# A change to a kernel

A Trainium2 kernel in Tile for eight cores. Each change is traced through the code before it is run; then its result is given, and at the end why.

## The inputs

From the reference program:

~~~python
D_MODEL = 1024
BATCH = 1
SEQ = 512
DEPTH = 2
CTX_LEN = 256
GRID_W = 64
DEEPNORM_ALPHA = (2.0 * DEPTH) ** 0.25
DEEPNORM_BETA = (8.0 * DEPTH) ** -0.25
LN_EPS = 1e-6
SSD_HEAD_DIM = 64
D_SSD = D_MODEL
SSD_HEADS = D_SSD // SSD_HEAD_DIM
SSD_GROUPS = 4
SSD_HPG = SSD_HEADS // SSD_GROUPS
SSD_STATE = 128
SSD_CHUNK = 128
CONV_W = 5
CONV_CH = D_SSD + 2 * SSD_GROUPS * SSD_STATE
POOL_GROUPS = 4
POOL_CH = D_MODEL // 8
POOL_WINDOWS = (2, 4, 8, 16)
POOL_OUT = D_MODEL // POOL_GROUPS
PEER_HEADS = 8
N_KEYS = 128
N_EXPERTS = N_KEYS * N_KEYS
PEER_TOPK = 16
PEER_QDIM = 256
D_HALF = PEER_QDIM // 2
PEER_BLOCK = 128
COL_B = D_SSD
COL_C = COL_B + SSD_GROUPS * SSD_STATE
COL_DTF = COL_C + SSD_GROUPS * SSD_STATE
COL_DTB = COL_DTF + SSD_HEADS
SCAN_COLS = COL_DTB + SSD_HEADS
COL_Z = SCAN_COLS
COL_POOL = COL_Z + D_SSD
COL_GP = COL_POOL + POOL_GROUPS * POOL_CH
COL_GS = COL_GP + D_MODEL
W_IN_COLS = COL_GS + D_MODEL
~~~

The reference program's inputs, by name, type and shape, before any split over the cores:

~~~text
x: bfloat16 [1, 512, 1024]
c: bfloat16 [1, 1024]
ctx: bfloat16 [1, 256, 1024]
c_ctx: bfloat16 [1024]
w_mod: bfloat16 [2, 1024, 6144]
b_mod: bfloat16 [2, 6144]
w_in: bfloat16 [2, 1024, 5664]
conv_w: bfloat16 [2, 5, 2048]
conv_b: bfloat16 [2, 2048]
a_log: bfloat16 [2, 2, 16]
dt_bias: bfloat16 [2, 2, 16]
d_skip: bfloat16 [2, 16]
ssd_norm_g: bfloat16 [2, 1024]
w_ssd_out: bfloat16 [2, 1024, 1024]
pool_w: bfloat16 [2, 4, 128, 256]
pool_scale: bfloat16 [2, 1024]
w_o: bfloat16 [2, 1024, 1024]
ln_g: bfloat16 [2, 2, 1024]
ln_b: bfloat16 [2, 2, 1024]
w_q: bfloat16 [2, 1024, 2048]
sub_keys: bfloat16 [2, 8, 2, 128, 128]
u_tab: bfloat16 [2, 16384, 1024]
v_tab: bfloat16 [2, 16384, 1024]
~~~

## The kernel

This version passes the check below. Parts that the changes do not touch are left out, as marked.

~~~python
import numpy as np
from contextlib import ExitStack, nullcontext
from concourse import mybir
import concourse.bass as bass
BF = mybir.dt.bfloat16
F16 = mybir.dt.float16
F32 = mybir.dt.float32
U16 = mybir.dt.uint16
A = mybir.AluOpType
AF = mybir.ActivationFunctionType
AX = mybir.AxisListType
GROUPS = [list(range(8))]
ALPHA = (2.0 * 2) ** 0.25
EPS = 1e-6
WINDOWS = (2, 4, 8, 16)
LN2 = 0.6931471805599453
def input_shard_spec():
    a = ("core_a", "core_b", "hbm")
    return {
        "x": (None, a, None),
        "ctx": (None, a, None),
        "w_mod": (None, None, a),
# ... lines 23 to 35 left out
def _box_counts(L, w):
    lo, hi = w // 2, w - 1 - w // 2
    t = np.arange(L)
    d = t[:, None] - t[None, :]
    m = ((d >= -lo) & (d <= hi)).astype(np.float64)
    return m, m.sum(0)
# ... lines 42 to 58 left out
    def __init__(self, name, T):
        self.hn = None
        self.name, self.T, self.NT, self.n = name, T, T // 128, T // 8
def kernel(tc, ins, outs):
    nc = tc.nc
    with ExitStack() as es:
        es.enter_context(nc.allow_non_contiguous_dma(reason="parameter loads"))
        es.enter_context(nc.allow_low_precision(reason="bf16 inputs"))
        es.enter_context(tc.block(name="body", schedule_with_timeline_sim=True))
        Kernel(tc, ins, outs, es).run()
class Kernel:
    def __init__(self, tc, ins, outs, es):
        self.tc, self.nc, self.ins, self.outs = tc, tc.nc, ins, outs
        self.sb = es.enter_context(tc.tile_pool(name="sb", bufs=1))
        self.psp = es.enter_context(tc.tile_pool(name="psp", bufs=4, space=bass.MemoryType.PSUM))
        self.uid = 0
        self.last = False
    def t(self, shape, dt, tag, bufs=1):
        self.uid += 1
        return self.sb.tile(shape, dt, name=f"{tag}_{self.uid}", tag=tag, bufs=bufs)
    def ps(self, shape, dt=F32, tag="sm"):
        self.uid += 1
        return self.psp.tile(shape, dt, name=f"ps{tag}_{self.uid}", tag=tag, bufs=2 if tag == "g" else 3)
    def xch(self, out, in_, pat, mode, stream=None):
        with self.tc.collective(replica_groups=GROUPS, shared_outs=[out], sems=1, stream=stream) as cc:
            inc = cc.remote_dma_broadcast_einops(out, in_, remote_sem=cc.sems[0], **{mode: pat})
            cc.wait_inc(cc.sems[0], inc, acquire=[out])
    def consts(self):
        nc, t = self.nc, self.t
        io = t([128, 128], F32, "io")
        nc.gpsimd.iota(io[:], pattern=[[1, 128]], base=0, channel_multiplier=0, allow_small_or_imprecise_dtypes=True)
        pi = t([128, 1], F32, "pi")
        nc.gpsimd.iota(pi[:], pattern=[[0, 1]], base=0, channel_multiplier=1, allow_small_or_imprecise_dtypes=True)
        self.ident = t([128, 128], BF, "ident")
        nc.vector.tensor_scalar(self.ident[:], io[:], pi[:, 0:1], None, A.is_equal)
# ... lines 94 to 98 left out
        for d, op in ((0, A.is_ge), (1, A.is_le)):
            tr = t([128, 128], F32, f"tri{d}")
            nc.vector.tensor_scalar(tr[:], io[:], pi[:, 0:1], None, op)
            self.tri.append(tr)
        self.neg2 = t([128, 2, 128], BF, "neg2")
        for j in range(2):
            nc.vector.tensor_scalar(self.neg2[:, j, :], io[:], pi[:, 0:1], -1e30, (A.is_lt, A.is_gt)[j], A.mult)
        self.identw = t([128, 128], F16, "identw")
        nc.vector.tensor_copy(self.identw[:], self.ident[:])
        self.ones = t([128, 128], F32, "ones")
# ... lines 109 to 123 left out
    def consts_late(self):
        self.iorep = self.t([128, 128, 16], BF, "iorep")
        self.nc.gpsimd.tensor_copy(self.iorep[:], self.iob[:].unsqueeze(2).to_broadcast([128, 128, 16]))
# ... lines 127 to 142 left out
    def load_cond(self, l):
        nc, ins, t = self.nc, self.ins, self.t
        W = t([128, 8, 768], BF, "ga")
        src = ins["w_mod"][l].rearrange("(k p) c -> p k c", p=128)
        for q in range(4):
            nc.sync.dma_start(out=W[:, 2 * q : 2 * q + 2, :], in_=src[:, 2 * q : 2 * q + 2, :])
        R = t([22, 128], BF, "rowc")
        eng = nc.scalar if l == 0 else nc.sync
        eng.dma_start(out=R[0:8, :], in_=ins["c"][0].rearrange("(k p) -> k p", p=128))
        eng.dma_start(out=R[8:16, :], in_=ins["c_ctx"].rearrange("(k p) -> k p", p=128))
        eng.dma_start(out=R[16:22, :], in_=ins["b_mod"][l].rearrange("(j p) -> j p", p=128))
        return dict(wmod=W, rowc=R)
    def load_small(self, l, P):
        nc, ins, t = self.nc, self.ins, self.t
        eng = nc.scalar if l == 0 else nc.sync
        R = t([52, 128], BF, "rows")
# ... lines 159 to 175 left out
        P.update(rows=R, dskb=dsk, cbr=cbr)
    def prep_small(self, l, P):
        nc, t = self.nc, self.t
        R = P["rows"]
        nc.vector.tensor_scalar(P["cbr"][:], P["cbr"][:], 0.5, None, A.mult)
        pt = self.ps([128, 49], BF)
# ... lines 182 to 200 left out
        P.update(par=par, hd=hdf, dsk=dskf, ps5=ps5, diag=dg)
    def mods(self, l, P):
        nc, t = self.nc, self.t
        W, R = P["wmod"], P["rowc"]
        pt = self.ps([128, 22], BF)
        nc.tensor.transpose(pt[:], R[:], self.ident[0:22, 0:22])
        pc = t([128, 22], F32, "parc")
        nc.vector.tensor_copy(pc[:], pt[:])
        sc = t([128, 8, 2], F16, f"silc{l}")
        cv = pc[:, 0:16].rearrange("p (s k) -> p k s", s=2)
        th = t([128, 8, 2], F32, "thc")
        nc.scalar.activation(th[:], cv, AF.Tanh, scale=0.5)
        nc.vector.tensor_scalar(th[:], th[:], 0.5, 0.5, A.mult, A.add)
        nc.vector.tensor_tensor(sc[:], th[:], cv, A.mult)
        pm = self.ps([128, 6, 2])
        for j in range(6):
            for k in range(8):
                nc.tensor.matmul(pm[:, j, :], lhsT=W[:, k, 128 * j : 128 * j + 128], rhs=sc[:, k, :], start=k == 0, stop=k == 7)
        mine = t([128, 6, 2], F32, f"modm{l}")
        nc.vector.tensor_tensor(mine[:], pm[:], pc[:, 16:22].unsqueeze(2).to_broadcast([128, 6, 2]), A.add)
        mod = t([128, 8, 6, 2], F32, f"mod{l}")
        self.xch(mod[:], mine[:], "R p j s -> S p R j s", "repeat")
        mv = mod[:].rearrange("p r j s -> p (r j) s")
        m = t([128, 2, 6, 8], F32, f"modv{l}")
        for s in range(2):
            nc.vector.tensor_copy(m[:, s], mv[:, :, s].rearrange("p (m k) -> p m k", k=8))
        for q in (1, 4):
            nc.vector.tensor_scalar(m[:, :, q, :], m[:, :, q, :], 1.0, None, A.add)
        P["mod"], P["mine"] = m, mine
    def fold(self, P, Pn, i, si, tag):
        nc = self.nc
        par, m = P["par"], Pn["mod"]
        s, h = (4, 3) if i == 0 else (1, 0)
        f = self.t([128, 2, 8], F32, tag)
        nc.vector.tensor_tensor(f[:, 0, :], par[:, 17 + 8 * i : 25 + 8 * i], m[:, si, s, :], A.mult)
        nc.vector.tensor_tensor(f[:, 1, :], par[:, 33 + 8 * i : 41 + 8 * i], m[:, si, s, :], A.mult)
        nc.vector.tensor_tensor(f[:, 1, :], f[:, 1, :], m[:, si, h, :], A.add)
        return f
    def load_layer(self, l, P, between=None):
        nc, ins, t = self.nc, self.ins, self.t
        W = ins["w_in"][l].rearrange("(k p) c -> p k c", p=128)
        wa = t([128, 8, 512], BF, "gac" if l == 0 else "sa_x")
        wb = t([128, 8, 256], BF, "wgt")
        pd = t([128, 8, 132], BF, "wpd")
        pid, g = self.pid, self.grp
        offs = [pid * 128, g * 128 + 1024, g * 128 + 1536, pid * 128 + 2080, pid * 128 + 3616, pid * 128 + 4640]
        def wa_(i):
            nc.sync.dma_start(out=wa[:, :, 128 * i : 128 * i + 128], in_=W[:, :, bass.ds(offs[i], 128)])
        nc.sync.dma_start(out=pd[:, :, 0:128], in_=W[:, :, bass.ds(g * 128 + 3104, 128)])
        nc.sync.dma_start(out=pd[:, :, 128:130], in_=W[:, :, bass.ds(pid * 2 + 2048, 2)])
        nc.sync.dma_start(out=pd[:, :, 130:132], in_=W[:, :, bass.ds(pid * 2 + 2064, 2)])
        wa_(0)
        if l == 0:
            between()
        with self.tc.issue_after(self.held.ins):
            wa_(1)
            wa_(2)
            wa_(3)
            for i in (4, 5):
                nc.sync.dma_start(out=wb[:, :, 128 * i - 512 : 128 * i - 384], in_=W[:, :, bass.ds(offs[i], 128)])
        P["win"], P["wgt"], P["wpd"] = wa, wb, pd
    def load_late(self, l, P):
        nc, ins, t = self.nc, self.ins, self.t
        ws = t([128, 8, 128], BF, "wssd")
        nc.sync.dma_start(out=ws[:], in_=ins["w_ssd_out"][l].rearrange("(k p) c -> p k c", p=128))
        pw = t([128, 128], BF, "poolw")
        nc.sync.dma_start(out=pw[:], in_=ins["pool_w"][l, 0])
        wo = []
        for q in range(4):
            wq_ = t([128, 8, 256], BF, "Gr%d" % q)
            nc.sync.dma_start(out=wq_[:], in_=ins["w_o"][l].rearrange("(k p) c -> p k c", p=128)[:, :, 256 * q : 256 * q + 256])
            wo.append(wq_)
        wq = t([128, 8, 256], BF, "wq")
        nc.sync.dma_start(out=wq[:], in_=ins["w_q"][l].rearrange("(k p) c -> p k c", p=128))
        sk = t([128, 2, 128], BF, "xb", bufs=2)
        nc.sync.dma_start(out=sk[:], in_=ins["sub_keys"][l, 0].rearrange("t k d -> k t d"))
        P.update(wssd=ws, poolw=pw, wo=wo, wq=wq)
        pt = self.ps([128, 2, 128], BF)
        for h in range(2):
            nc.tensor.transpose(pt[:, h, :], sk[:, h, :], self.ident[:])
        skT = t([128, 2, 128], BF, "skT")
        nc.vector.tensor_copy(skT[:], pt[:])
        P["skT"] = skT
    def load_u0(self, P, l=0):
        P["u0"] = self.t([128, 8, 1024], BF, "ga")
        src = self.ins["u_tab"][l].rearrange("(e p) d -> p e d", p=128)
        for q in range(4):
            self.nc.sync.dma_start(out=P["u0"][:, 2 * q : 2 * q + 2, :], in_=src[:, 2 * q : 2 * q + 2, :])
    def load_tabs(self, l, P, part=range(8), act=False):
        nc, ins, t = self.nc, self.ins, self.t
        uT = P["uT"] if "uT" in P else t([128, 8, 2048], BF, "uT")
        usrc = ins["u_tab"][l].rearrange("(e p) d -> p e d", p=128)
        for q in part:
            if "u0" in P and q < 4:
                ur = P["u0"][:, 2 * q : 2 * q + 2, :]
            else:
                ur = t([128, 2, 1024], BF, "gch", bufs=2)
                nc.sync.dma_start(out=ur[:], in_=usrc[:, 2 * q : 2 * q + 2, :])
            for e in range(2):
                pt = self.ps([128, 8, 128], BF, tag="g")
                for k in range(8):
                    nc.tensor.transpose(pt[:, k, :], ur[:, e, 128 * k : 128 * k + 128], self.ident[:])
                ee = 2 * q + e
                if ee % 2 or act:
                    nc.scalar.copy(uT[:, :, 128 * ee : 128 * ee + 128], pt[:])
                else:
                    nc.vector.tensor_copy(uT[:, :, 128 * ee : 128 * ee + 128], pt[:])
        P["uT"], P["l"] = uT, l
    def load_x(self, S):
        nc, t = self.nc, self.t
        src = self.ins["x" if S.name == "x" else "ctx"][0]
        xr = t([S.n, 1024], BF, "r" if S.name == "x" else "y2")
        nc.scalar.dma_start(out=xr[:], in_=src)
        pt = self.ps([128, 8, S.n], BF)
        for k in range(8):
            nc.tensor.transpose(pt[:, k, :], xr[:, 128 * k : 128 * k + 128], self.ident[0 : S.n, 0 : S.n])
        xs = t([128, 8, S.n], BF, "hs" if S.name == "x" else "mr")
        nc.vector.tensor_copy(xs[:], pt[:])
        S.res = t([128, 8, S.n], F32, "res_" + S.name)
        nc.vector.tensor_copy(S.res[:], pt[:])
        return xs
    def send_x(self, S, xs):
        S.xall = self.t([128, 8, 8, S.n], BF, "sa_" + S.name)
        self.xch(S.xall[:], xs[:], "R p k t -> S p k R t", "repeat", S.stream)
    def first_h(self, S, P):
        nc = self.nc
        m = P["mod"]
        si = 0 if S.name == "x" else 1
        S.h = self.t([128, 8, S.T], F16, "h_" + S.name)
        for k in range(8):
            src = S.xall[:, k].rearrange("p r t -> p (r t)")
            if k % 2:
                nc.scalar.activation(S.h[:, k, :], src, AF.Identity, scale=m[:, si, 1, k : k + 1], bias=m[:, si, 0, k : k + 1])
            else:
                nc.vector.tensor_scalar(S.h[:, k, :], src, m[:, si, 1, k : k + 1], m[:, si, 0, k : k + 1], A.mult, A.add)
    def gemm(self, S, W, c0):
        pt = self.ps([128, S.T], tag="mm")
        for k in range(8):
            self.nc.tensor.matmul(pt[:], lhsT=W[:, k, c0 : c0 + 128], rhs=S.h[:, k, :], start=k == 0, stop=k == 7)
        return pt
    def gemm2(self, S, W, c0, tag="mm"):
        pt = self.ps([128, S.T], tag=tag)
        pv = pt[:].rearrange("p (r t) -> p r t", r=8)
        hv = S.h[:].rearrange("p k (r t) -> p k r t", r=8)
        for off in range(0, S.n, 32):
            for k in range(8):
                self.nc.tensor.matmul(pv[:, :, off : off + 32], lhsT=W[:, k, c0 : c0 + 128], rhs=hv[:, k, :, off : off + 32], start=k == 0, stop=k == 7, skip_group_check=True)
        return pt
    def front(self, S, P, full):
        ni = 3 if full else 2
        S.cv = []
        split = S.h is S.hn and S.T == 512
        if not split:
            self.tok(S, P, full)
            with self.tc.issue_after(self.mark_dve.ins) if S.h is S.hn else nullcontext():
                self.dts(S, P)
        pt = [self.gemm2(S, P["win"], 0), self.gemm2(S, P["win"], 128)] if split else [self.gemm(S, P["win"], 0), self.gemm(S, P["win"], 128)]
        if split:
            pt.append(self.gemm2(S, P["win"], 256, "sm"))
            self.tok(S, P, full)
            self.dts(S, P)
        for i in range(ni):
            self.conv(S, P, i, pt[i])
            if i == 0 and full and not split:
                pt.append(self.gemm(S, P["win"], 256))
    def tok(self, S, P, full):
        nc, t = self.nc, self.t
        NT = S.NT
        S.u = t([128, NT, 128], BF, "u_" + S.name) if full else None
        S.dt = t([128, 4, NT], F32, "dt_" + S.name)
        c0 = 0 if full else 128
        for i in range(NT):
            pt = self.ps([128, 132 - c0])
            for k in range(8):
                nc.tensor.matmul(pt[:], lhsT=S.h[:, k, 128 * i : 128 * i + 128], rhs=P["wpd"][:, k, c0:132], start=k == 0, stop=k == 7)
            if full:
                nc.scalar.copy(S.u[:, i, :], pt[:, 0:128])
            nc.vector.tensor_tensor(S.dt[:, :, i], pt[:, 128 - c0 : 132 - c0], P["hd"][:, 0], A.add)
    def conv(self, S, P, i, pt):
        nc, t, T = self.nc, self.t, S.T
        pp = t([128, T + 4], BF, "pp")
        nc.gpsimd.memset(pp[:, 0:2], 0.0)
        nc.gpsimd.memset(pp[:, T + 2 : T + 4], 0.0)
        nc.vector.tensor_copy(pp[:, 2 : T + 2], pt[:])
        pc = self.ps([128, T], tag="mm")
        for tap in range(5):
            nc.tensor.matmul(pc[:], lhsT=P["diag"][:, 5 * i + tap, :], rhs=pp[:, tap : tap + T], start=tap == 0, stop=False)
        nc.tensor.matmul(pc[:], lhsT=P["cbr"][:, i, :], rhs=self.ones1[0:1, 0:1].to_broadcast([1, T]), start=False, stop=True)
        o = t([128, T], BF, f"cv{i}_" + S.name)
        th = t([128, T], F32, "th", bufs=2)
        nc.scalar.activation(th[:], pc[:], AF.Tanh)
        nc.vector.scalar_tensor_tensor(o[:], th[:], 1.0, pc[:], A.add, A.mult)
        S.cv.append(o)
    def gates(self, S, P):
        nc, t = self.nc, self.t
        T = S.T
        pt = self.gemm(S, P["win"], 384)
        S.sz = t([128, T], BF, "sz_" + S.name)
        th = t([128, T], F32, "th", bufs=2)
        nc.scalar.activation(th[:], pt[:], AF.Tanh, scale=0.5)
        nc.vector.scalar_tensor_tensor(S.sz[:], th[:], 1.0, pt[:], A.add, A.mult)
    def merge_gates(self, S, P):
        nc, t = self.nc, self.t
        T = S.T
        S.gates = []
        for i in range(2):
            with self.tc.issue_after(self.mark_pr.ins) if i and T == 512 else nullcontext():
                pt = self.gemm(S, P["wgt"], 128 * i)
            o = t([128, T], BF, f"sg{i}_" + S.name)
            nc.scalar.activation(o[:], pt[:], AF.Tanh, scale=0.5)
            S.gates.append(o)
    def dts(self, S, P):
        nc, t, NT = self.nc, self.t, S.NT
        na = t([128, 4, NT], F32, "na")
        nc.vector.scalar_tensor_tensor(na[:], S.dt[:], -1.0, S.dt[:], A.mult, A.min)
        nc.scalar.activation(na[:], na[:], AF.Exp)
        nc.scalar.activation(na[:], na[:], AF.Ln, bias=1.0)
        nc.vector.scalar_tensor_tensor(S.dt[:], S.dt[:], 0.0, na[:], A.max, A.add)
        S.dta = t([128, 4, NT], F32, "dta_" + S.name)
        nc.vector.tensor_tensor(S.dta[:], S.dt[:], P["hd"][:, 1].unsqueeze(2).to_broadcast([128, 4, NT]), A.mult)
    def ssd(self, S, P, full, init):
        self.ssd_pre(S)
        self.ssd_states(S, full)
        self.ssd_rec(S, full, init)
        if full:
            self.ssd_dec(S)
            self.gates(S, P)
    def ssd_pre(self, S):
        nc, t = self.nc, self.t
        T, NT, nm = S.T, S.NT, S.name
        pa = self.ps([128, 2, 4, NT])
        for d in range(2):
            nc.tensor.matmul(pa[:, 0, 2 * d : 2 * d + 2, :], lhsT=self.tri[d][:], rhs=S.dta[:, 2 * d : 2 * d + 2, :], start=True, stop=True)
        nc.tensor.matmul(pa[:, 1], lhsT=self.ones[:], rhs=S.dta[:], start=True, stop=True)
        nac = S.nac = t([128, 4, NT], F32, "nac_" + nm)
        nc.vector.tensor_scalar(nac[:], pa[:, 0], -1.0, None, A.mult)
        co = S.co = t([128, 4, NT], F32, "co_" + nm)
        nc.vector.tensor_tensor(co[:], pa[:, 1], nac[:], A.add)
        nc.scalar.activation(co[:], co[:], AF.Exp)
        nc.vector.tensor_tensor(co[:], co[:], S.dt[:], A.mult)
        cd = S.cd = t([128, 4, NT], F32, "cd_" + nm)
        nc.scalar.activation(cd[:], pa[:, 1], AF.Exp)
    def ssd_states(self, S, full):
        nc, t = self.nc, self.t
        T, NT, nm = S.T, S.NT, S.name
        xT, BT = S.cv[0], S.cv[1]
        co = S.co
        S.xdt, S.st = xdt, st = [None] * NT, [None] * NT
        S.order = order = range(NT) if NT == 2 else (0, 3, 1, 2)
        for c in order:
            sl = slice(128 * c, 128 * c + 128)
            pt = self.ps([128, 2, 128], BF)
            nc.tensor.transpose(pt[:, 0, :], xT[:, sl], self.ident[:])
            nc.tensor.transpose(pt[:, 1, :], BT[:, sl], self.ident[:])
            xb = t([128, 2, 128], BF, "xb", bufs=2)
            nc.vector.tensor_copy(xb[:], pt[:])
            xv = xb[:, 0, :].rearrange("s (h p) -> s h p", h=2).unsqueeze(1).to_broadcast([128, 2, 2, 64])
            sv = lambda z: z[:, :, c].rearrange("s (d h) -> s d h", d=2).unsqueeze(3).to_broadcast([128, 2, 2, 64])
            xs = t([128, 4, 64], BF, "xst")
            nc.vector.tensor_tensor(xs[:].rearrange("s (d h) p -> s d h p", d=2), xv, sv(co), A.mult)
            pst = self.ps([128, 4, 64])
            nc.tensor.matmul(pst[:], lhsT=xb[:, 1, :], rhs=xs[:], start=True, stop=True)
            stt = t([128, 4, 64], F32, "st", bufs=4)
            nc.vector.tensor_copy(stt[:], pst[:])
            st[c] = stt
            if full:
                xd = t([128, 4, 64], BF, "xdt", bufs=4)
                nc.gpsimd.tensor_tensor(xd[:].rearrange("s (d h) p -> s d h p", d=2), xv, sv(S.dt), A.mult)
                xdt[c] = xd
    def ssd_rec(self, S, full, init):
        nc, t = self.nc, self.t
        NT, nm, cd, st = S.NT, S.name, S.cd, S.st
        h = t([128, 4, 64], F32, "hst_" + nm)
        if init is None:
            nc.gpsimd.memset(h[:], 0.0)
        else:
            nc.gpsimd.tensor_copy(h[:], init[:])
        S.hin = hin = t([128, NT, 4, 64], BF, "hin") if full else None
        for i in range(NT):
            for d, eng in enumerate((nc.gpsimd, nc.gpsimd)):
                c = i if d == 0 else NT - 1 - i
                hs = h[:, 2 * d : 2 * d + 2, :]
                if full:
                    nc.scalar.copy(hin[:, c, 2 * d : 2 * d + 2, :], hs)
                    if i == NT - 1 and init is not None:
                        continue
                eng.tensor_tensor(hs, hs, cd[:, 2 * d : 2 * d + 2, c].unsqueeze(2).to_broadcast([128, 2, 64]), A.mult)
                eng.tensor_tensor(hs, hs, st[c][:, 2 * d : 2 * d + 2, :], A.add)
        S.hfin = h
    def ssd_states_all(self, S, full):
        nc, t = self.nc, self.t
        NT, co = S.NT, S.co
        S.order = range(NT)
        pt = self.ps([128, NT, 2, 128], BF)
        for c in range(NT):
            for i in range(2):
                nc.tensor.transpose(pt[:, c, i, :], S.cv[i][:, 128 * c : 128 * c + 128], self.ident[:])
        S.xdt, S.st = [], []
        for g in range(NT // 2):
            c2 = slice(2 * g, 2 * g + 2)
            xb = t([128, 2, 2, 128], BF, "st", bufs=4)
            nc.vector.tensor_copy(xb[:], pt[:, c2])
            xs = t([128, 2, 4, 64], BF, "st", bufs=4)
            pst = self.ps([128, 2, 4, 64], tag="mm" if full else "sm")
            for c in range(2):
                xv = xb[:, c, 0, :].rearrange("s (h p) -> s h p", h=2).unsqueeze(1).to_broadcast([128, 2, 2, 64])
                sv = lambda z: z[:, :, 2 * g + c].rearrange("s (d h) -> s d h", d=2).unsqueeze(3).to_broadcast([128, 2, 2, 64])
                nc.vector.tensor_tensor(xs[:, c].rearrange("s (d h) p -> s d h p", d=2), xv, sv(co), A.mult)
                nc.tensor.matmul(pst[:, c], lhsT=xb[:, c, 1, :], rhs=xs[:, c], start=True, stop=True)
                S.st.append(pst[:, c])
                if full:
                    xd = t([128, 4, 64], BF, "xdt", bufs=4)
                    nc.gpsimd.tensor_tensor(xd[:].rearrange("s (d h) p -> s d h p", d=2), xv, sv(S.dt), A.mult)
                    S.xdt.append(xd)
    def ssd_scan0(self, S):
        nc = self.nc
        h = S.hfin = self.t([128, 4, 64], F32, "hst_" + S.name)
        for d in range(2):
            hs, sl = h[:, 2 * d : 2 * d + 2, :], slice(2 * d, 2 * d + 2)
            nc.vector.tensor_tensor(hs, S.st[d][:, sl], S.cd[:, sl, 1 - d].unsqueeze(2).to_broadcast([128, 2, 64]), A.mult)
            nc.vector.tensor_tensor(hs, hs, S.st[1 - d][:, sl], A.add)
    def ssd_scan(self, S, init):
        nc, t, NT = self.nc, self.t, S.NT
        S.hin = hin = t([128, NT, 4, 64], BF, "hin")
# ... lines 525 to 534 left out
    def ssd_dec(self, S):
# ... lines 536 to 540 left out
        for c in S.order:
            sl = slice(128 * c, 128 * c + 128)
            pe = self.ps([128, 4, 128], tag="g")
            for j in range(4):
                nc.tensor.matmul(pe[:, j, :], lhsT=S.dta[:, j, c : c + 1].to_broadcast([128, 128]), rhs=self.tri[j // 2][:], start=j == 0, stop=False, skip_group_check=True)
            E = t([128, 4, 128], BF, "E", bufs=2)
            nc.scalar.activation(E[:], pe[:], AF.Exp)
            cs = Ct[:, c]
            nc.vector.tensor_tensor(cs, S.cv[2][:, sl].unsqueeze(1).to_broadcast([128, 4, 128]), E[:], A.mult)
            Cs[c] = cs
            nc.tensor.matmul(pe[:].rearrange("p (d h) l -> p d h l", d=2), lhsT=self.ident[:], rhs=self.neg2[:].unsqueeze(2).to_broadcast([128, 2, 2, 128]), start=False, stop=True, skip_group_check=True)
            dec = t([128, 4, 128], BF, "dec", bufs=2)
            for j in range(4):
                nc.scalar.activation(dec[:, j, :], pe[:, j, :], AF.Exp, bias=nac[:, j, c : c + 1])
            pcb = self.ps([128, 128])
            nc.tensor.matmul(pcb[:], lhsT=BT[:, sl], rhs=S.cv[2][:, sl], start=True, stop=True)
            cb = t([128, 128], BF, "cb", bufs=2)
            nc.vector.tensor_copy(cb[:], pcb[:])
# ... lines 559 to 561 left out
        S.W, S.Cs = W, Cs
    def ssd_out(self, S, P):
# ... lines 564 to 566 left out
        xdt, W, Cs, hin = S.xdt, S.W, S.Cs, S.hin
        py = self.ps([128, T], tag="mm")
        for c in range(NT):
            for hd in range(2):
# ... lines 571 to 575 left out
        S.yg = S.sz
# ... lines 577 to 580 left out
        for c in range(NT):
            self.mark_pr = nc.tensor.matmul(pr[:, c : c + 1], lhsT=sq[:, 128 * c : 128 * c + 128], rhs=self.ones1[:], start=True, stop=True)
        col = t([128, NT], F32, "col")
        nc.vector.tensor_copy(col[:], pr[:])
        cols = t([128, 8, NT], F32, "cols_" + nm)
        self.xch(cols[:], col[:], "R p c -> S p R c", "repeat", S.stream)
        S.cols = cols
    def ssd_norm(self, S, P):
        nc, t = self.nc, self.t
        T, NT, nm = S.T, S.NT, S.name
        cols = S.cols
        csel = t([128, NT, 8], F32, "csel")
        nc.vector.tensor_tensor(csel[:], cols[:].rearrange("p r c -> p c r"), self.sel[:].unsqueeze(1).to_broadcast([128, NT, 8]), A.mult)
        ss = t([128, NT], F32, "ss")
        nc.vector.tensor_reduce(ss[:], csel[:], AX.X, A.add)
        nc.vector.tensor_scalar(ss[:], ss[:], 1.0 / 256, EPS, A.mult, A.add)
        r = t([128, NT], F32, "rry")
        nc.gpsimd.tensor_tensor(r[:], ss[:], self.mhalf[:, 0:1].to_broadcast([128, NT]), A.pow)
        rs = t([128, 2, NT], BF, "rsp")
        nc.vector.tensor_copy(rs[:, 0, :], r[:])
        nc.vector.tensor_tensor(rs[:, 1, :], r[:], rs[:, 0, :], A.subtract)
        S.rs = rs
    def ssd_norm2(self, S, P):
        nc, t = self.nc, self.t
        T, NT, nm, rs = S.T, S.NT, S.name, S.rs
        pb = self.ps([128, T])
        for c in range(NT):
            for q in range(2):
                self.mark_pb = nc.tensor.matmul(pb[:, 128 * c : 128 * c + 128], lhsT=rs[:, q, c : c + 1].to_broadcast([128, 128]), rhs=self.ident[:], start=q == 0, stop=q == 1)
        yn = t([128, T], BF, "tb", bufs=2)
        self.mark_yn = nc.vector.scalar_tensor_tensor(yn[:], S.yg[:], P["par"][:, 15:16], pb[:], A.mult, A.mult)
        S.yall = t([128, 8, T], BF, "sa_" + nm)
        S.yn = yn
        self.xch(S.yall[:], yn[:], "R p t -> S p R t", "repeat", S.stream)
    def warm(self, src, n):
        pt = self.ps([128, 512], tag="mm")
        for _ in range(n):
            self.nc.tensor.matmul(pt[:, 0 : src.shape[-1]], lhsT=self.identw[:] if src.dtype == F16 else self.ident[:], rhs=src, start=True, stop=True)
    def pool(self, S, P):
        nc, t = self.nc, self.t
        T, NT, nm = S.T, S.NT, S.name
        self.merge_gates(S, P)
        mask = t([128, NT, T], BF, "vt", bufs=2)
        nc.sync.dma_start(out=mask[:], in_=S.dm[bass.ds(self.grp, 1)].rearrange("a (i p) t -> p (a i) t", p=128))
        icnt = t([128, T], F32, "r")
        nc.sync.dma_start(out=icnt[:], in_=S.di[bass.ds(self.grp, 1)].rearrange("a b t -> (a b) t").broadcast_to([128, T]))
        pm = self.ps([128, T], tag="mm")
        for i in range(NT):
            nc.tensor.matmul(pm[:], lhsT=S.u[:, i, :], rhs=mask[:, i, :], start=i == 0, stop=i == NT - 1)
        mx = t([128, T], BF, "tb", bufs=2)
        nc.vector.tensor_tensor(mx[:], pm[:], icnt[:], A.mult)
        pp = self.ps([128, T], tag="mm")
        nc.tensor.matmul(pp[:], lhsT=P["poolw"][:], rhs=mx[:], start=True, stop=True)
        S.gp = S.gates[0]
        nc.vector.tensor_scalar(S.gates[0][:], S.gates[0][:], 1.0, P["ps5"][:, 0:1], A.add, A.mult)
        nc.vector.tensor_tensor(S.gp[:], pp[:], S.gates[0][:], A.mult)
    def ln_in(self, S, v, part, ps, gate, res, nk):
        nc, n = self.nc, v.shape[-1]
        if part == 0:
            self.vq = self.t([128, 8, 2, n], BF, "y2")
        k = slice(part * nk, part * nk + nk)
        nc.vector.tensor_tensor(v[:, k], ps, gate[:, k].unsqueeze(2).to_broadcast([128, nk, n]), A.mult)
        nc.vector.scalar_tensor_tensor(v[:, k], res[:, k], ALPHA, v[:, k], A.mult, A.add)
        nc.vector.tensor_copy(self.vq[:, k, 0, :], v[:, k])
        self.mark_act = nc.scalar.activation(self.vq[:, k, 1, :], v[:, k], AF.Square)
    def layer_norm(self, S, v, i, P, f, off, n, out, send=None):
# ... lines 647 to 649 left out
        for k in range(8):
            nc.tensor.matmul(pst[:], lhsT=self.onesb[:], rhs=vq[:, k], start=k == 0, stop=k == 7)
        if self.last and out is not None:
            self.warm(vq[:, 0:4].rearrange("p k a t -> p (k a t)"), 29)
        mu = t([128, n], F32, "mu")
# ... lines 655 to 681 left out
    def tail(self, S, P):
        nc, t = self.nc, self.t
        T, n, nm = S.T, S.n, S.name
        si = S.si
        py = self.ps([128, T], tag="mm")
        for k in range(8):
            self.mark_wssd = nc.tensor.matmul(py[:], lhsT=P["wssd"][:, k, :], rhs=S.yall[:, k, :], start=k == 0, stop=k == 7)
# ... lines 689 to 696 left out
        S.mr = mr
    def tail2(self, S, P):
        nc, t = self.nc, self.t
        T, n, nm = S.T, S.n, S.name
        si, mr = S.si, S.mr
        m = P["mod"]
        v = t([128, 8, n], F32, "v")
        for q in range(2):
            pm = self.ps([128, 4, n], tag="mm")
            for i in range(4):
                o = 4 * q + i
                for k in range(8):
                    nc.tensor.matmul(pm[:, i, :], lhsT=P["wo"][o // 2][:, k, 128 * (o % 2) : 128 * (o % 2) + 128], rhs=mr[:, k, :], start=k == 0, stop=k == 7)
            self.ln_in(S, v, q, pm[:], m[:, si, 2, :], S.res, 4)
        if self.last:
            self.warm(mr[:].rearrange("p k t -> p (k t)"), 6)
        h2 = t([128, 8, n], F16, "hs")
        S.h = t([128, 8, T], F16, "h_" + nm)
        hv = S.h[:].rearrange("p k (r t) -> p k r t", r=8)
        self.layer_norm(S, v, 0, P, self.fold(P, P, 0, si, f"f0{nm}"), 0, n, h2, lambda: self.xch(hv, h2[:], "R p k t -> S p k R t", "repeat", S.stream))
    def peer_topk(self, S, off, P):
        nc, t = self.nc, self.t
        n, T, NT = 32, 256, 2
        hv = S.h[:].rearrange("p k (r t) -> p k r t", r=8)[:, :, :, off : off + n]
        qT = t([128, 2, T], F16, "pp")
        for h in range(2):
            pt = self.ps([128, T], tag="mm")
            for k in range(8):
                nc.tensor.matmul(pt[:].rearrange("p (r t) -> p r t", r=8), lhsT=P["wq"][:, k, 128 * h : 128 * h + 128], rhs=hv[:, k], start=k == 0, stop=k == 7)
            nc.scalar.copy(qT[:, h, :], pt[:])
        top = t([128, NT, 16], F32, "top", bufs=2)
        L = t([128, NT, 3, 16], BF, "L", bufs=2)
        for i in range(NT):
            pt = self.ps([128, 2, 128])
            for h in range(2):
                nc.tensor.matmul(pt[:, h, :], lhsT=qT[:, h, 128 * i : 128 * i + 128], rhs=P["skT"][:, h, :], start=True, stop=True)
            sc = t([128, 2, 128], F32, "st", bufs=4)
            nc.scalar.copy(sc[:], pt[:])
# ... lines 735 to 772 left out
        nc.vector.scalar_tensor_tensor(ex[:], ex[:], 1.0, ed[:], A.add, A.mult)
        sm = t([128, NT], F32, "smx")
        nc.vector.tensor_reduce(sm[:], ex[:], AX.X, A.add)
        nc.vector.reciprocal(sm[:], sm[:])
        nc.vector.tensor_tensor(L[:, :, 2, :], ex[:], sm[:].unsqueeze(2).to_broadcast([128, NT, 16]), A.mult)
        return L
    def peer_send(self, L, stream):
        nc, t = self.nc, self.t
        n, T, NT = 32, 256, 2
        LT = t([16, 3, T], BF, "hin")
        for i in range(NT):
            pt = self.ps([16, 3, 128], BF)
            for q in range(3):
                self.mark_send = nc.tensor.transpose(pt[:, q, :], L[:, i, q, :], self.ident[:])
            nc.scalar.copy(LT[:, :, 128 * i : 128 * i + 128], pt[:])
        Lk = t([128, 3, n], BF, "Lk", bufs=3)
        self.xch(Lk[:], LT[:], "R s c (S t) -> S (R s) c t", "rearrange", stream)
        return Lk
    def peer_build(self, Lk, stream):
        nc, t = self.nc, self.t
        Gs_, self.marks_g = [], []
        for b in range(2):
# ... lines 795 to 797 left out
            for q in range(2):
                o = t([128, 128, 16], BF, f"oh{q}")
                nc.vector.tensor_tensor(o[:], self.iorep[:], Lk[:, q, sl].unsqueeze(1).to_broadcast([128, 128, 16]), A.is_equal)
                oh.append(o)
            nc.vector.tensor_tensor(oh[0][:], oh[0][:], Lk[:, 2, sl].unsqueeze(1).to_broadcast([128, 128, 16]), A.mult)
            for q in range(4):
                pg = self.ps([128, 4, 128], tag="g")
                for z in range(4):
                    tt = 4 * q + z
                    self.mark_g = nc.tensor.matmul(pg[:, z, :], lhsT=oh[1][:, :, tt], rhs=oh[0][:, :, tt], start=True, stop=True)
                dst = Gs[:, :, 4 * q : 4 * q + 4]
                src = pg[:].rearrange("p t i -> p i t")
                nc.scalar.copy(dst, src)
            self.marks_g.append(self.mark_g)
            G = t([128, 8, 16, 16], BF, "Gr%d" % ((self.gi + b) % 4))
            Gs_.append(G)
            self.xch(G[:], Gs[:].rearrange("p (s i) t -> p s i t", s=8), "R p S i t -> S p R i t", "rearrange", stream)
        self.gi += 2
        return Gs_
    def peer_act(self, S, P, after={}, after_ex={}):
        nc, t = self.nc, self.t
        T, nm = S.T, S.name
        S.ga = t([128, 16, T], BF, "ga" if nm == "x" else "gac")
        ins = ex = None
        for e in range(16):
            ins = after.get(e, ins)
            ex = after_ex.get(e, ex)
            with self.tc.issue_after(ins.ins) if ins is not None else nullcontext():
                pt = self.gemm(S, P["uT"], 128 * e)
            with self.tc.issue_after(ex.ins) if ex is not None else nullcontext():
                nc.scalar.activation(S.ga[:, e, :], pt[:], AF.Gelu_apprx_tanh)
    def peer_mask(self, S, off, G):
        nc = self.nc
        gv = S.ga[:].rearrange("p e (r t) -> p e r t", r=8)
        for eh in range(4):
            es = slice(4 * eh, 4 * eh + 4)
            for b in range(2):
                w = gv[:, es, :, off + 16 * b : off + 16 * b + 16]
                nc.vector.tensor_tensor(w, w, G[b][:, :, es, :].rearrange("p r e t -> p e r t"), A.mult)
    def vload(self, l, q, vt=None):
        if vt is None:
            vt = self.t([128, 16, 256], BF, "vt", bufs=2)[:]
        ins = self.nc.sync.dma_start(out=vt, in_=self.ins["v_tab"][l].rearrange("(e p) d -> p e d", p=128)[:, :, 256 * q : 256 * q + 256])
        return vt, ins
    def hold(self, src, dt):
        return self.nc.sync.dma_start(out=self.t([128, 1], dt, "hold2")[:], in_=src)
    def vrest(self, l):
        w = self.t([128, 2, 16, 256], BF, "uT")
        return [self.vload(l, 2 + q, w[:, q])[0] for q in range(2)]
    def peer_out(self, S, off, n, P, nextP, v, pre=None):
        nc, t = self.nc, self.t
        nm, T = S.name, 8 * n
        si = S.si
        po = t([128, 8, T], BF, "h_c" if nm == "c" else "gac")
        gv = S.ga[:].rearrange("p e (r t) -> p e r t", r=8)[:, :, :, off : off + n]
        pov = po[:].rearrange("p d (s t) -> p d s t", s=8)
        pr = t([128, 2, 8, 4, n] if off else [128, 8, 8, n], BF, "sa_c")
        for d in range(8):
            if d == 2 and pre is not None:
                with self.tc.issue_after(mark.ins):
                    pre()
            vt = v[d // 2]
            pt = self.ps([128, T], tag="mm")
            for e in range(16):
                mark = nc.tensor.matmul(pt[:].rearrange("p (r t) -> p r t", r=8), lhsT=vt[:, e, 128 * (d % 2) : 128 * (d % 2) + 128], rhs=gv[:, e], start=e == 0, stop=e == 15)
            if d % 2:
                nc.vector.tensor_copy(po[:, d, :], pt[:])
            else:
                nc.scalar.copy(po[:, d, :], pt[:])
            if off and d % 4 == 3:
                dd = slice(d - 3, d + 1)
                self.xch(pr[:, d // 4], pov[:, dd], "R p d S t -> S p R d t", "rearrange", "a" if d == 3 else S.stream)
        if not off:
            self.xch(pr[:], pov, "R p d S t -> S p R d t", "rearrange", S.stream)
        return lambda: self.peer_fin(S, off, n, P, nextP, po, pr)
    def peer_fin(self, S, off, n, P, nextP, po, pr):
        nc, t = self.nc, self.t
        nm, si = S.name, S.si
        self.pr = pr
        m = P["mod"]
        v = t([128, 8, n], F32, "v")
        nq = 2 if off else 1
        for q in range(nq):
            if nextP is None and q:
                self.warm(po[:, 7, :], 8)
            ps = self.ps([128, 8 // nq, n], tag="mm")
            for r in range(8):
                nc.tensor.matmul(ps[:], lhsT=self.ident[:], rhs=pr[:, q, r] if off else pr[:, r], start=r == 0, stop=r == 7)
            self.ln_in(S, v, q, ps[:], m[:, si, 5, :], S.res[:, :, off : off + n], 8 // nq)
        if nextP is not None:
            hs = t([128, 8, n], F16, "hs")
            if off == 0:
                S.hn = t([128, 8, S.T], F16, "h_" + nm)
            hv = S.hn[:].rearrange("p k (r t) -> p k r t", r=8)[:, :, :, off : off + n]
            self.layer_norm(S, v, 1, P, self.fold(P, nextP, 1, si, f"f1{nm}"), off, n, hs, lambda: self.xch(hv, hs[:], "R p k t -> S p k R t", "repeat", S.stream))
            if off + n == S.n:
                S.h = S.hn
        else:
            self.layer_norm(S, v, 1, P, None, off, n, None)
    def finish(self, S, off, n):
        nc, t = self.nc, self.t
        xb = S.xb
        pt = self.ps([128, 2, 128], BF)
        for k in range(8):
            nc.tensor.transpose(pt[32 * (k // 2) : 32 * (k // 2) + 32, k % 2, :], xb[:, k, :], self.ident[:])
        xo = t([128, 256], BF, "r")
        nc.vector.tensor_copy(xo[:], pt[:].rearrange("p k c -> p (k c)"))
        xa = t([128, 8, 256], BF, "oh1" if off else "oh0")
        self.xch(xa[:], xo[:], "R p d -> S p R d", "repeat", None if off else "c")
        dst = self.outs[0][0].rearrange("(r p) d -> p r d", r=8)[off : off + n]
        for q in range(4):
            (nc.scalar if q % 2 else nc.sync).dma_start(out=dst[:, :, 256 * q : 256 * q + 256], in_=xa[32 * q : 32 * q + 32])
    def tables(self, X, C):
        import ml_dtypes
        nc, t = self.nc, self.t
        mx, ix, mc, ic = _pool_tables()
        selt = np.zeros((4, 8), np.float32)
        for g in range(4):
            selt[g, 2 * g : 2 * g + 2] = 1
        ds = nc.inline_tensor(selt)
        self.sel = t([128, 8], F32, "sel")
        nc.sync.dma_start(out=self.sel[:], in_=ds[bass.ds(self.grp, 1)].broadcast_to([128, 8]))
        pool_mask = nc.inline_tensor(mx.astype(ml_dtypes.bfloat16))
        pool_cnt = nc.inline_tensor(ix)
        X.dm, X.di = pool_mask, pool_cnt
        pool_mask_c = nc.inline_tensor(mc.astype(ml_dtypes.bfloat16))
        pool_cnt_c = nc.inline_tensor(ic)
        C.dm, C.di = pool_mask_c, pool_cnt_c
    def run(self):
        nc, t = self.nc, self.t
        self.pid = nc.sync.partition_id()
        self.grp = self.pid // 2
        X, C = Stream("x", 512), Stream("c", 256)
        X.si, C.si = 0, 1
        X.stream, C.stream = None, "c"
        self.gi = 0
        self.consts()
        P0 = self.load_cond(0)
        xs = [self.load_x(S) for S in (X, C)]
        self.send_x(X, xs[0])
        self.send_x(C, xs[1])
        self.mods(0, P0)
        self.warm(xs[0][:].rearrange("p k t -> p (k t)"), 16)
        def between():
            self.held = nc.sync.dma_start(out=t([128, 1], F32, "hold")[:], in_=P0["mine"][:, 0, 0:1])
        self.load_small(0, P0)
        self.load_layer(0, P0, between)
        with self.tc.issue_after(self.held.ins):
            self.tables(X, C)
        self.prep_small(0, P0)
        self.first_h(C, P0)
        self.front(C, P0, True)
        self.ssd(C, P0, True, None)
        self.first_h(X, P0)
        self.ssd_out(C, P0)
        self.front(X, P0, True)
        self.ssd_norm(C, P0)
        self.ssd_pre(X)
        self.ssd_states_all(X, True)
        self.ssd_scan(X, C.hfin)
        self.ssd_dec(X)
        self.gates(X, P0)
        with self.tc.issue_after(self.held.ins):
            self.load_late(0, P0)
        with self.tc.issue_after(self.held.ins):
            self.consts_late()
            self.load_u0(P0)
            self.ssd_norm2(C, P0)
            self.pool(C, P0)
            self.tail(C, P0)
            self.ssd_out(X, P0)
            self.ssd_norm(X, P0)
            self.ssd_norm2(X, P0)
            self.tail2(C, P0)
            self.load_tabs(0, P0, (4, 5, 6, 7, 0))
            self.pool(X, P0)
            self.tail(X, P0)
            with self.tc.issue_after(self.mark_wssd.ins), self.tc.issue_after(self.mark_mg.ins):
                self.load_tabs(0, P0, (1, 2, 3))
            self.tail2(X, P0)
            h1 = self.hold(X.h[:, 0, 0:1], F16)
            with self.tc.issue_after(h1.ins):
                P1 = self.load_cond(1)
            with self.tc.issue_after(self.mark_dve.ins):
                lc = self.peer_topk(C, 0, P0)
            lc = self.peer_send(lc, "c")
            h2 = self.hold(lc[:, 0, 0:1], BF)
            with self.tc.issue_after(h2.ins):
                vc, vi = zip(*[self.vload(0, q) for q in range(2)])
            self.peer_act(C, P0)
            self.mods(1, P1)
            with self.tc.issue_after(vi[1].ins):
                self.load_small(1, P1)
                self.load_layer(1, P1)
            gc = self.peer_build(lc, "c")
            la = self.peer_topk(X, 0, P0)
            ex_a = self.mark_ex
            lb = self.peer_topk(X, 32, P0)
            la = self.peer_send(la, "a")
            ga = self.peer_build(la, "a")
            lb = self.peer_send(lb, None)
            self.peer_mask(C, 0, gc)
            self.peer_act(X, P0, {}, {8: ex_a})
            self.peer_mask(X, 0, ga)
            self.prep_small(1, P1)
            gb = self.peer_build(lb, None)
            v = list(vc) + self.vrest(0)
            fin = self.peer_out(C, 0, 32, P0, P1, v)
            fin = self.peer_out(X, 0, 32, P0, P1, v, fin)
            self.peer_mask(X, 32, gb)
            self.peer_out(X, 32, 32, P0, P1, v, fin)()
            self.front(C, P1, False)
            h4 = self.hold(self.pr[:, 1, 7, 0, 0:1], BF)
            with self.tc.issue_after(h4.ins):
                self.load_u0(P1, 1)
            self.load_tabs(1, P1, (4, 5, 0, 1), True)
            self.front(X, P1, True)
            self.ssd_pre(C)
            self.ssd_pre(X)
            self.ssd_states_all(C, False)
            self.ssd_scan0(C)
            with self.tc.issue_after(vi[1].ins):
                self.load_late(1, P1)
            self.ssd_states_all(X, True)
            self.ssd_scan(X, C.hfin)
            self.ssd_dec(X)
            self.gates(X, P1)
            self.ssd_out(X, P1)
            self.ssd_norm(X, P1)
            self.ssd_norm2(X, P1)
            with self.tc.issue_after(self.mark_pb.ins), self.tc.issue_after(self.mark_yn.ins):
                self.load_tabs(1, P1, (2,))
            self.pool(X, P1)
            self.warm(X.yn[:], 5)
            self.last = True
            self.tail(X, P1)
            with self.tc.issue_after(self.mark_mg.ins):
                self.load_tabs(1, P1, (3,))
            self.tail2(X, P1)
            self.load_tabs(1, P1, (6, 7))
            h2 = self.hold(X.h[:, 0, 0:1], F16)
            with self.tc.issue_after(h2.ins):
                v = [self.vload(1, q)[0] for q in range(2)]
                v.append(self.vload(1, 2, self.t([128, 16, 256], BF, "sa_x")[:])[0])
            la = self.peer_topk(X, 0, P1)
            ex_a = self.mark_ex
            lb = self.peer_topk(X, 32, P1)
            ex_b = self.mark_ex
            la = self.peer_send(la, "a")
            after = {6: self.mark_send}
            ga = self.peer_build(la, "a")
            after[10], after[12] = self.marks_g
            lb = self.peer_send(lb, None)
            after[14] = self.mark_send
            gb = self.peer_build(lb, None)
            self.peer_act(X, P1, after, {5: ex_a, 11: ex_b})
            h3 = self.hold(gb[0][:, 0, 0, 0:1], BF)
            with self.tc.issue_after(h3.ins):
                v.append(self.vload(1, 3, self.t([128, 16, 256], BF, "uT")[:])[0])
            self.peer_mask(X, 0, ga)
            fin = self.peer_out(X, 0, 32, P1, None, v)
            self.peer_mask(X, 32, gb)
            def fin_a():
                fin()
                self.finish(X, 0, 32)
            self.peer_out(X, 32, 32, P1, None, v, fin_a)()
            self.finish(X, 32, 32)
~~~

## The check

Each version is built for the chip and then run in the instruction-level simulator with its race detector on. The run must end, and the outputs must be finite and agree with the reference within bounds. A version can fail by a data race, a semaphore race, a deadlock, NaN or inf, wrong values, a read of memory that it has not written, or a refusal by the build. The simulator fills memory that was never written with NaN and refuses most reads of bytes that still belong to an earlier tile. Tile gives a tile its slot at its first write; tiles of one tag take their slots in the order in which the code first writes them, while other ready work may be reordered; a deadlock over slots is found when the kernel is built.

## Change 1, to the kernel above

~~~diff
--- before.py
+++ after.py
@@ -346,6 +346,8 @@
             for k in range(8):
                 self.nc.tensor.matmul(pv[:, :, off : off + 32], lhsT=W[:, k, c0 : c0 + 128], rhs=hv[:, k, :, off : off + 32], start=k == 0, stop=k == 7, skip_group_check=True)
         return pt
+    def front_a(self, S, P):
+        S.pt = [self.gemm2(S, P["win"], 128 * i, "sm" if i == 2 else "mm") for i in range(3)]
     def front(self, S, P, full):
         ni = 3 if full else 2
         S.cv = []
@@ -354,9 +356,8 @@
             self.tok(S, P, full)
             with self.tc.issue_after(self.mark_dve.ins) if S.h is S.hn else nullcontext():
                 self.dts(S, P)
-        pt = [self.gemm2(S, P["win"], 0), self.gemm2(S, P["win"], 128)] if split else [self.gemm(S, P["win"], 0), self.gemm(S, P["win"], 128)]
+        pt = S.pt if split else [self.gemm(S, P["win"], 0), self.gemm(S, P["win"], 128)]
         if split:
-            pt.append(self.gemm2(S, P["win"], 256, "sm"))
             self.tok(S, P, full)
             self.dts(S, P)
         for i in range(ni):
@@ -1006,12 +1007,14 @@
             fin = self.peer_out(X, 0, 32, P0, P1, v, fin)
             self.peer_mask(X, 32, gb)
             self.peer_out(X, 32, 32, P0, P1, v, fin)()
+            self.front_a(X, P1)
             self.front(C, P1, False)
             h4 = self.hold(self.pr[:, 1, 7, 0, 0:1], BF)
             with self.tc.issue_after(h4.ins):
                 self.load_u0(P1, 1)
+            self.front(X, P1, True)
             self.load_tabs(1, P1, (4, 5, 0, 1), True)
-            self.front(X, P1, True)
+            h5 = self.hold(X.h[:, 0, 32:33], F16)
             self.ssd_pre(C)
             self.ssd_pre(X)
             self.ssd_states_all(C, False)
@@ -1026,7 +1029,7 @@
             self.ssd_norm(X, P1)
             self.ssd_norm2(X, P1)
             with self.tc.issue_after(self.mark_pb.ins), self.tc.issue_after(self.mark_yn.ins):
-                self.load_tabs(1, P1, (2,))
+                self.load_tabs(1, P1, (2,), True)
             self.pool(X, P1)
             self.warm(X.yn[:], 5)
             self.last = True
@@ -1034,7 +1037,8 @@
             with self.tc.issue_after(self.mark_mg.ins):
                 self.load_tabs(1, P1, (3,))
             self.tail2(X, P1)
-            self.load_tabs(1, P1, (6, 7))
+            with self.tc.issue_after(h5.ins):
+                self.load_tabs(1, P1, (6, 7))
             h2 = self.hold(X.h[:, 0, 0:1], F16)
             with self.tc.issue_after(h2.ins):
                 v = [self.vload(1, q)[0] for q in range(2)]
~~~

### Trace

1. Hunks in order.
 - `front_a` is new: it stores three `gemm2` results in `S.pt`, on PSUM tags "mm", "mm", "sm".
 - `front` takes `pt = S.pt` when `split`, and the "sm" gemm inside `front` goes away.
 - In `run`, `self.front_a(X, P1)` comes before `self.front(C, P1, False)`. `front(X, P1, True)` moves ahead of `load_tabs(1, P1, (4, 5, 0, 1), True)`. `h5` is a new DMA that reads `X.h[:, 0, 32:33]` into tag "hold2".
 - `load_tabs(1, P1, (2,), True)` sends all its copies to ScalarE.
 - `load_tabs(1, P1, (6, 7))` is placed under `issue_after(h5.ins)`.

2. Does `S.pt` exist whenever `split` holds? `split = S.h is S.hn and S.T == 512` can hold only for X, and only once `S.h = S.hn` is set in `peer_fin` (off 32 + n 32 = 64 = S.n). The layer 0 calls have `hn` None while `S.h` is a tile, so they are not split. The final `peer_out(X, 32, ...)()` runs `peer_fin` before `front_a(X, P1)`. The name is written before it is read.

3. PSUM slots. `bufs=2 if tag == "g" else 3` gives g 2, mm 3, sm 3. An X tile of [128, 512] F32 is 2048 bytes, one bank, so 8 banks are used in all. The Trainium skill's PSUM page gives 8 banks per partition, so the pool is full and no fourth "mm" slot exists.

4. Tag "mm", in the order of first writes after the change. `front_a` writes X0 and X1. `front(C, P1, False)` is not split (T = 256), so it runs `tok`, `dts`, then `[self.gemm(S, P["win"], 0), self.gemm(S, P["win"], 128)]`: C0 and C1, both with `tag="mm"`. Then `conv` for i = 0, 1 writes `pc = self.ps([128, T], tag="mm")`: call these pcC0 and pcC1. Then come pcX0, pcX1, pcX2. The sequence is X0, X1, C0, C1, pcC0, pcC1, pcX0, ...

5. Who frees X0 and X1? Their only reader is `nc.vector.tensor_copy(pp[:, 2 : T + 2], pt[:])` in `conv` of X, called from `front(X, P1, True)`. That copy writes a tile `pp = t([128, T + 4], BF, "pp")` with the default `bufs=1`. The "pp" order is ppC0, ppC1, ppX0, ppX1, ppX2. Each needs the one before it released, which means its five tap matmuls are done.

6. First trip by hand. X0, X1 and C0 fill the three slots. C1 waits. Can C0 be freed? Its copy into ppC0 needs only the "pp" slot, which earlier users such as `qT` have left, so the copy runs and C0's slot goes to C1. This point does not block, provided the copy is allowed to move ahead of C1's gemm.

7. Next trip: pcC0 needs a slot; the holders are X0, X1 and C1.
 - C1 is freed by its copy into ppC1. ppC1 waits for ppC0.
 - ppC0 is freed by the matmuls `nc.tensor.matmul(pc[:], lhsT=P["diag"][:, 5 * i + tap, :], rhs=pp[:, tap : tap + T], ...)` with i = 0, which write pcC0.
 - X0 and X1 are freed by copies into ppX0 and ppX1, which stand behind ppC1 in the "pp" order.
 So pcC0 waits for a slot, and every release of a slot waits for pcC0. Could pcC0 be written before C1 and take C0's slot? Not while one tag's tiles are first written in code order: C1 comes first. The cycle closes.

8. Did the earlier order have this cycle? There, C0 and C1 held two slots and pcC0 took the third; X0 and X1 followed only after C's conv. The extra two long-lived tiles are what this change adds, and no printed line relieves them: the third X tile sits on "sm", so it neither helps nor hurts "mm".

9. Tag "sm" briefly. One slot is held by X2. `tok` of C and of X use the two others, each freed by the add or copy that follows. This closes.

10. `h5`: it reads the second-half columns of X's h tile, written by the exchange in `layer_norm`, whose call passes `hv`; its "hold2" tile is [128, 1], as for the other holds. `X.h` is next replaced in `tail2`, a new tile of tag "h_x" that waits for this read. `issue_after(h5.ins)` orders sync-queue DMAs behind an earlier one. No fault is found there.

11. `load_tabs` with `act=True`: `nc.scalar.copy` from PSUM into SBUF is an access that the Trainium skill's PSUM page allows ScalarE. The copies write the same `uT` columns. The move of parts 4, 5, 0, 1 behind `front(X)` touches tag "g" and "gch" only, which `front` does not use.

12. Weighing: the only fault is the slot cycle between "mm" (three slots) and "pp" (one slot). It depends on no timing, since X0, X1 and C1 hold the slots on every order that the tags permit. Forecast: a deadlock over slots, found when the kernel is built.

Verdict before the run: it deadlocks (chance of passing: 4 in 100).

### Result

The version deadlocked.

~~~text
concourse.bass_interp.DeadlockException: Deadlock detected!
Tile pp_573_3369 (needed by I-3370, InstMemset from kernel.py::383) is waiting for a slot of tag 'pp' of pool 'sb' (bufs=1); all of that tag's slots are held by pp_569_3354.
Tile psmm_570_3358 (needed by I-3359, InstMatmult from kernel.py::388) is waiting for a slot of tag 'mm' of pool 'psp' (bufs=3); all of that tag's slots are held by psmm_559_3257, psmm_560_3274, psmm_568_3345.
Tile E_661_3740 (needed by I-3741, InstActivation from kernel.py::548) is waiting for a slot of tag 'E' of pool 'sb' (bufs=2); all of that tag's slots are held by E_651_3702, E_656_3721.
If the tiles on a line above must be live at the same time, raise bufs= for their tag or give some of them another tag.
Core 0, ins I-3360, InstMatmult from kernel.py::388 deadlocked waiting for instruction I-3359, InstMatmult from kernel.py::388 to start in instruction I-3360
Core 0, ins I-3361, InstMatmult from kernel.py::388 deadlocked waiting for instruction I-3360, InstMatmult from kernel.py::388 to start in instruction I-3361
Core 0, ins I-3364, InstMatmult from kernel.py::389 deadlocked waiting for instruction I-3363, InstMatmult from kernel.py::388 to start in instruction I-3364
Core 0, ins I-3367, InstActivation from kernel.py::392 deadlocked waiting for instruction I-3364, InstMatmult from kernel.py::389 to complete in instruction I-3367
Core 0, ins I-3368, InstTensorScalarPtr from kernel.py::393 deadlocked waiting for instruction I-3367, InstActivation from kernel.py::392 to complete in instruction I-3368
Core 0, ins I-3374, InstMatmult from kernel.py::388 deadlocked waiting for instruction I-3370, InstMemset from kernel.py::383 to complete in instruction I-3374
Core 0, ins I-3374, InstMatmult from kernel.py::388 deadlocked waiting for instruction I-3372, InstTensorCopy from kernel.py::385 to complete in instruction I-3374
Core 0, ins I-3374, InstMatmult from kernel.py::388 deadlocked waiting for instruction I-3359, InstM
~~~

## Trying a fix

Step 7 found it: psmm_559, psmm_560 and psmm_568 are X0, X1 and C1; psmm_570 is pcC0; pp_569 and pp_573 are ppC0 and ppC1. One repair takes X0 and X1 off "mm"; tag "g" has two one-bank slots, idle until load_tabs.

~~~diff
--- before.py
+++ after.py
@@ -348,5 +348,5 @@
         return pt
     def front_a(self, S, P):
-        S.pt = [self.gemm2(S, P["win"], 128 * i, "sm" if i == 2 else "mm") for i in range(3)]
+        S.pt = [self.gemm2(S, P["win"], 128 * i, "sm" if i == 2 else "g") for i in range(3)]
     def front(self, S, P, full):
         ni = 3 if full else 2
~~~

C0, C1 and pcC0 now fill "mm", so ppC0 can be released. X0 and X1 follow the "g" tiles of peer_build and are copied out in front(X, P1, True), before load_tabs writes "g". Each takes 2048 bytes, so the total stays eight banks. X2 leaves two "sm" slots for tok. The waiting E tile needs C's and X's convolutions to finish and should follow. A fault hidden by the build stop is the remaining risk. Chance of passing: 88 in 100.

The patched version passed the check.

The run confirms that moving X0 and X1 to "g" breaks the slot cycle and that the other hunks pass with it; none was tested alone, and nothing was run on a chip. The patch cures the fault. In return, `load_tabs` in layer 1 must wait for a copy of X0 or X1 before it reuses a "g" slot. C's `pc` in `conv` is another place, untested.

## Why change 1 failed

The deciding rule is in the code and in the check's statement: `bufs=2 if tag == "g" else 3`, with tiles of one tag first written in code order. Two tiles whose readers come after another stage leave that stage one "mm" slot, which is too few for its second gemm and its first `conv` output together. They must be held together because "pp" has one slot: the second gemm cannot be copied out until the first `conv` output has been written. In the kernel before the change, C's `front` ran before X's gemms, so C's two tiles left a third slot free.

On a chip. The build stops while the instructions are being ordered, so no program exists and nothing reaches a chip.

The trace in hindsight. Steps 6 and 7 decided it. Step 8's account of the earlier order holds against the code.

Step 11 is false in "touches tag "g" and "gch" only". Parts 0 and 1 read `P["u0"]`, which has tag "ga", and `load_tabs` also allocates "uT". `front` uses neither tag, so the step's conclusion about `front` survives.

Step 10 rests on `layer_norm`, which is partly left out, for the write of `hv`. The patched version keeps `h5`, the `load_tabs` moves and `act=True`, and it passes, which settles those doubts for the simulator.

To carry over. When a change hoists matmul results ahead of another stage on the same PSUM tag, list the tag's first writes in code order and count the slots still held when that stage needs its own output tile. Follow each held tile to its reader, including the single-slot SBUF tile that the reader must write.
